# A change to a kernel

A Trainium2 kernel in Tile. Each change is traced through the code before it is run; then its result is given, and at the end why.

## The inputs

From the reference program:

~~~python
D_MODEL = 1024
BATCH = 1
SEQ = 512
DEPTH = 2
POOL_WINDOWS = (2, 4, 8, 16)
N_POOL_GROUPS = len(POOL_WINDOWS)
POOL_WIDTH = D_MODEL
POOL_GROUP = POOL_WIDTH // N_POOL_GROUPS
SSD_EXPAND = 2
SSD_INNER = SSD_EXPAND * D_MODEL
SSD_HEAD_DIM = 64
SSD_HEADS = SSD_INNER // SSD_HEAD_DIM
SSD_GROUPS = 4
SSD_HEADS_PER_GROUP = SSD_HEADS // SSD_GROUPS
SSD_STATE = 128
SSD_CONV = 5
SSD_CHUNK = 128
SSD_CONV_CH = SSD_INNER + 2 * SSD_GROUPS * SSD_STATE
N_BRANCHES = 2
D_FF = 2816
FFN_CONV = 3
ALPHA = (2 * DEPTH) ** 0.25
BETA = (8 * DEPTH) ** -0.25
LN_EPS = 1e-5
RMS_EPS = 1e-5
IN_SPLITS = (POOL_WIDTH, POOL_WIDTH + SSD_INNER, POOL_WIDTH + SSD_INNER + SSD_CONV_CH,
             POOL_WIDTH + SSD_INNER + SSD_CONV_CH + 2 * SSD_HEADS)
IN_COLS = IN_SPLITS[-1] + N_BRANCHES * D_MODEL
kernel_name = 'hybrid_pool_ssd_convffn_encoder'
_drawn_inputs = setup_inputs
def setup_inputs(seed: int = 0) -> dict:
    key = jax.random.key(seed)
    ks = jax.random.split(key, 21)
    nrm = lambda k, shp, sc: jax.random.normal(k, shp, jnp.float32) * sc
    L = DEPTH
    dt0 = jnp.exp(jax.random.uniform(ks[8], (L, 2, SSD_HEADS), jnp.float32,
                                     np.log(1e-3), np.log(1e-1)))
    return {
        'x': nrm(ks[0], (BATCH, SEQ, D_MODEL), 1.0),
        'w_in': nrm(ks[1], (L, D_MODEL, IN_COLS), D_MODEL ** -0.5),
        'pool_w': nrm(ks[2], (L, N_POOL_GROUPS, POOL_GROUP, POOL_GROUP), POOL_GROUP ** -0.5),
        'pool_scale': 1.0 + nrm(ks[3], (L, POOL_WIDTH), 0.02),
        'ssd_conv_w': nrm(ks[4], (L, SSD_CONV, SSD_CONV_CH), SSD_CONV ** -0.5),
        'ssd_conv_b': nrm(ks[5], (L, SSD_CONV_CH), 0.02),
        'a_log': jnp.log(jax.random.uniform(ks[6], (L, 2, SSD_HEADS), jnp.float32, 1.0, 16.0)),
        'dt_bias': dt0 + jnp.log(-jnp.expm1(-dt0)),
        'd_skip': 1.0 + nrm(ks[7], (L, SSD_HEADS), 0.02),
        'ssd_norm_g': 1.0 + nrm(ks[9], (L, SSD_INNER), 0.02),
        'w_ssd_proj': nrm(ks[10], (L, SSD_INNER, D_MODEL), SSD_INNER ** -0.5),
        'w_out': nrm(ks[11], (L, D_MODEL, D_MODEL), BETA * D_MODEL ** -0.5),
        'ln1_g': 1.0 + nrm(ks[12], (L, D_MODEL), 0.02),
        'ln1_b': nrm(ks[13], (L, D_MODEL), 0.02),
        'w_up': nrm(ks[14], (L, D_MODEL, 2 * D_FF), D_MODEL ** -0.5),
        'ffn_conv_w': nrm(ks[15], (L, FFN_CONV, 2 * D_FF), FFN_CONV ** -0.5),
        'ffn_conv_b': nrm(ks[16], (L, 2 * D_FF), 0.02),
        'w_down': nrm(ks[17], (L, D_FF, D_MODEL), BETA * D_FF ** -0.5),
        'ln2_g': 1.0 + nrm(ks[18], (L, D_MODEL), 0.02),
        'ln2_b': nrm(ks[19], (L, D_MODEL), 0.02),
    }
def setup_inputs(seed=0):
    import zlib
    import numpy as np
    out = dict(_drawn_inputs(seed))
    spreads = {}
    factors = {'pool_scale': 8.0,
     'ssd_conv_b': 6.519,
     'd_skip': 8.0,
     'ssd_norm_g': 8.0,
     'ffn_conv_b': 6.077}
    for name, (base, spread) in spreads.items():
        noise = np.random.default_rng([zlib.crc32(name.encode()), seed]).standard_normal(out[name].shape)
        drawn = base * np.exp(spread * noise) if base else spread * noise
        out[name] = __import__('jax').numpy.asarray(drawn.astype(out[name].dtype))
    for name, factor in factors.items():
        out[name] = (out[name] * factor).astype(out[name].dtype)
    return out
~~~

## The kernel

This version passes the check below. Parts that the changes do not touch are left out, as marked.

~~~python
from contextlib import ExitStack, nullcontext
from functools import partial
import concourse.bass as bass
import concourse.tile as tile
from concourse import mybir
from concourse.masks import make_identity
from concourse._compat import with_exitstack
F32 = mybir.dt.float32
F32R = mybir.dt.float32r
I32 = mybir.dt.int32
AF = mybir.ActivationFunctionType
ALU = mybir.AluOpType
PSUM = bass.MemoryType.PSUM
DRAM = bass.MemoryType.DRAM
P = 128
T = 512
D = 1024
KD = D // P
NCH = T // P
NL = 2
DFF = 2816
KF = DFF // P
ALPHA = (2 * NL) ** 0.25
EPS = 1e-5
WINDOWS = (2, 4, 8, 16)
OFF_Z = 1024
OFF_X = 3072
OFF_B = 5120
OFF_C = 5632
OFF_DT = 6144
OFF_G0 = 6208
OFF_G1 = 7232
NEG = -1.0e30
class WeightStream:
    def __init__(self, nc, tc, pool, plan, ahead, raw_bufs, bufs):
        self.nc, self.tc, self.pool = nc, tc, pool
        self.plan = plan
        self.subs = [(i, j) for i, r in enumerate(plan) for j in r["order"]]
        self.ahead = ahead
        self.raw_bufs, self.bufs = raw_bufs, bufs
        self.raw = {}
        self.done = {}
        self.next_raw = 0
        self.next_sub = 0
        self.pos = 0
        self.seq = []
        self.extra = {}
    def set_order(self, seq):
        self.seq = seq
    def _load(self, i):
        r = self.plan[i]
        raw = self.pool.tile([P, 2048], F32, tag="wraw", name=f"wraw{i}", bufs=self.raw_bufs)
        off = 0
        for src in r["srcs"]:
            _, a, b = src.shape
            self.nc.sync.dma_start(
                raw[:, off : off + a * b].rearrange("p (a b) -> p a b", a=a), src
            )
            off += a * b
        self.raw[i] = raw
    def load(self, n):
        while self.next_raw < n:
            self._load(self.next_raw)
            self.next_raw += 1
    def _split(self, s):
        i, view = self.seq[s]
        self.load(i + 1)
        src = view(self.raw[i])
        _, a, b = src.shape
        if s in self.extra:
            pool, bufs = self.extra[s]
        else:
            pool, bufs = self.pool, self.bufs
        h = pool.tile([P, 1024], F32R, tag="wh", name=f"wh{s}", bufs=bufs)
        l = pool.tile([P, 1024], F32R, tag="wl", name=f"wl{s}", bufs=bufs)
# ... lines 76 to 80 left out
    def fill(self, n):
        with self.tc.high_priority():
            while self.next_sub < min(n, len(self.seq)):
                self._split(self.next_sub)
                self.next_sub += 1
    def get(self, ahead=None):
        self.fill(self.pos + 1 + (self.ahead if ahead is None else ahead))
        r = self.done.pop(self.pos)
        self.pos += 1
        return r
class Job:
    def __init__(self, gen, ready):
        self.gen, self.ready, self.done = gen, ready, False
class Background:
    def __init__(self):
        self.jobs = []
        self.now = 0
    def spawn(self, gen, delay=0):
        job = Job(gen, self.now + delay)
        self.jobs.append(job)
        return job
    def tick(self):
        self.now += 1
        for job in list(self.jobs):
            if job.ready > self.now:
                continue
            try:
                wait = next(job.gen)
            except StopIteration:
                job.done = True
                self.jobs.remove(job)
                continue
            if wait:
                job.ready = self.now + wait
                return
    def finish(self, job):
        while not job.done:
            self.tick()
def weight_plan(l, w_in, pool_w, w_ssd_proj, w_out, w_up, w_down):
    raws, seq = [], []
    def rows(w, k0, k1, c0, c1):
        return w[l, k0 * P : k1 * P, c0:c1].rearrange("(k p) c -> p k c", p=P)
    def add(srcs, views):
        i = len(raws)
        raws.append({"srcs": srcs, "order": range(len(views))})
        return [(i, v) for v in views]
    def shaped(off, a, b):
        return lambda r: r[:, off : off + a * b].rearrange("p (a b) -> p a b", a=a)
    def cols(off, a, b, b0, b1):
        return lambda r: r[:, off : off + a * b].rearrange("p (a b) -> p a b", a=a)[:, :, b0:b1]
    def pair(w, c0):
        return add([rows(w, 0, KD, c0, c0 + 256)],
                   [cols(0, KD, 256, 0, 128), cols(0, KD, 256, 128, 256)])
    def ktiles(w, k0, k1, c0, n):
        return add([rows(w, k0, k1, c0, c0 + n)],
                   [shaped((k - k0) * n, 1024 // n, n) for k in range(k0, k1, 1024 // n)])
    def ssdp(g):
        r = []
        for half in range(2):
            c0 = half * 512
            r += add([rows(w_ssd_proj, 4 * g, 4 * g + 4, c0, c0 + 512)],
                     [cols(0, 4, 512, 0, 256), cols(0, 4, 512, 256, 512)])
        return r
    def bc(g):
        return add([rows(w_in, 0, KD, OFF_B + g * P, OFF_B + (g + 1) * P),
                    rows(w_in, 0, KD, OFF_C + g * P, OFF_C + (g + 1) * P)],
                   [shaped(0, KD, P), shaped(KD * P, KD, P)])
    def unit(u):
        return pair(w_in, OFF_X + 256 * u) + ktiles(w_in, 0, KD, OFF_Z + 256 * u, 256)
    def pooled(g):
        r = pair(w_in, 256 * g)
        r += pair(w_in, OFF_G0 + 256 * g)
        r += add([pool_w[l, g].rearrange("(k p) c -> p k c", p=P)], [shaped(0, 2, 256)])
        return r
    def gated(g):
        return pair(w_in, OFF_G1 + 256 * g)
    def tokens(w, kn):
        r = []
        for half in range(2):
            for k in range(0, kn, 4):
                r += ktiles(w, k, min(k + 4, kn), half * 512, 512)
        return r
    seq += add([rows(w_in, 0, KD, OFF_DT, OFF_DT + 64)], [shaped(0, KD, 64)])
    for g in range(4):
        seq += bc(g) + unit(2 * g) + unit(2 * g + 1)
        if g == 1:
            seq += pooled(0)
        if g > 0:
            seq += ssdp(g - 1)
    seq += pooled(1) + gated(0) + ssdp(3) + gated(1)
    for g in (2, 3):
        seq += pooled(g) + gated(g)
    seq += tokens(w_out, KD)
    for j in range(0, KF, 2):
        a = pair(w_up, j * P)
        b = pair(w_up, DFF + j * P)
        seq += [a[0], b[0], a[1], b[1]]
    seq += tokens(w_down, KF)
    return raws, seq
@with_exitstack
def tile_hybrid_pool_ssd_convffn_encoder(
    ctx: ExitStack,
    tc: tile.TileContext,
    x: bass.AP,
    w_in: bass.AP,
    pool_w: bass.AP,
    pool_scale: bass.AP,
# ... lines 188 to 204 left out
):
# ... lines 206 to 208 left out
    base = ctx.enter_context(tc.tile_pool(name="base", bufs=1))
    psa = ctx.enter_context(tc.tile_pool(name="psa", bufs=4, space=PSUM))
    psb = ctx.enter_context(tc.tile_pool(name="psb", bufs=4, space=PSUM))
    dram = ctx.enter_context(tc.tile_pool(name="dram", bufs=1, space=DRAM))
    def bank_a(name):
        return psa.tile([P, 512], F32, tag="a", name=name)
    def bank_b(name):
        return psb.tile([P, 512], F32, tag="b", name=name)
    ident = base.tile([P, P], F32, name="ident")
    make_identity(nc, ident)
    ones = base.tile([P, P], F32, name="ones")
    nc.gpsimd.memset(ones, 1.0)
    def triangle(name, pattern_step, channel, base_value):
        t = base.tile([P, P], F32, name=name)
        nc.gpsimd.affine_select(
            out=t, in_=ones, pattern=[[pattern_step, P]], compare_op=ALU.is_ge, fill=0.0,
            base=base_value, channel_multiplier=channel,
        )
        return t
    tri_f = triangle("tri_f", 1, -1, 0)
    tri_b = triangle("tri_b", -1, 1, 0)
    after = triangle("after", -1, 1, -1)
    before = triangle("before", 1, -1, -1)
    ctx.enter_context(tc.manual_schedule(engines={mybir.EngineType.PE}))
    raws, seq = [], []
# ... lines 234 to 237 left out
    wpool = ctx.enter_context(tc.tile_pool(name="wpool", bufs=1))
    ws = WeightStream(nc, tc, wpool, raws, 2, 2, 3)
    ws.set_order(seq)
    xts = {}
    def new_xt(tag):
        xts["h"] = base.tile([P, KD, T], F32R, tag="xth", name=f"xth{tag}")
        xts["l"] = base.tile([P, KD, T], F32R, tag="xtl", name=f"xtl{tag}")
    def mm3(ps, ah, al, bh, bl, first, last):
        nc.tensor.matmul(ps, lhsT=ah, rhs=bh, start=first, stop=False)
        nc.tensor.matmul(ps, lhsT=ah, rhs=bl, start=False, stop=False)
        nc.tensor.matmul(ps, lhsT=al, rhs=bh, start=False, stop=last)
    def transpose_x(c, k0, xc, tag):
        ps = bank_b(f"xtp{tag}_{c}_{k0}")
# ... lines 251 to 262 left out
    def queue_transposes(c, xc, tag):
        for k0 in (0, 4):
            xq.append(partial(transpose_x, c, k0, xc, tag))
    def param_rows(name, srcs):
        t = small.tile([P, P], F32, tag=name, name=f"{name}c")
        o = 0
        for s in srcs:
            nc.gpsimd.dma_start(t[o : o + s.shape[0], :], s)
            o += s.shape[0]
        return t, o
    def columns(tn):
        t, n = tn
        ps = bank_b("colp")
        nc.tensor.transpose(ps[:, :n], t[:n, :], ident[:n, :n])
        nc.vector.tensor_copy(t[:, :n], ps[:, :n])
    small = ctx.enter_context(tc.tile_pool(name="small", bufs=1))
    acd = [dram.tile([64, T], F32, name=f"acd{l}") for l in range(NL)]
    xsp = dram.tile([T, D], F32, name="xsp")
    bg = Background()
    xq = []
    def feature_tiles(name, n):
        tiles = []
        for i in range(n):
            wh, wl = ws.get()
            ps = bank_a(f"{name}{i}")
            for k in range(KD):
                mm3(ps[: wh.shape[2], :], wh[:, k, :], wl[:, k, :], xts["h"][:, k, :],
                    xts["l"][:, k, :], k == 0, k == KD - 1)
                if k % 2:
                    bg.tick()
            tiles.append(ps)
        return tiles
    def first_tiles(name, n, fresh=False):
        tiles = [bank_a(f"{name}{i}") for i in range(n)]
        def transpose_to(left):
            while len(xq) > left:
                done = xq.pop(0)()
            return done
        got = [ws.get(0)] if fresh else []
# ... lines 302 to 305 left out
        for t0, before in (
            (0, {(0, n - 1): 4, (1, n - 2): 2, (1, n - 1): 1}), (256, {(0, n - 1): 0})
        ):
# ... lines 309 to 319 left out
    def conv(dst, ps, taps, bias):
        mid = len(taps) // 2
        nc.scalar.activation(dst, ps, AF.Identity, bias=bias, scale=taps[mid])
        for j, tap in enumerate(taps):
            s = j - mid
            if s == 0:
                continue
            o0, o1 = max(0, -s), T - max(0, s)
            nc.vector.scalar_tensor_tensor(
                dst[:, o0:o1], ps[:, o0 + s : o1 + s], tap, dst[:, o0:o1],
                op0=ALU.mult, op1=ALU.add,
            )
    def rsqrt(pool, v, name):
        n = v.shape[1]
        i = pool.tile([P, n], I32, tag="rsi", name=f"rsi{name}", bufs=2)
        t = pool.tile([P, n], F32, tag="rst", name=f"rst{name}", bufs=2)
        nc.vector.tensor_scalar(i, v.bitcast(I32), 1, None, op0=ALU.arith_shift_right)
        nc.vector.tensor_scalar(i, i, -1.0, float(0x5F3759DF), op0=ALU.mult, op1=ALU.add)
        y = i.bitcast(F32)
        for _ in range(3):
            nc.vector.tensor_tensor(t, y, y, op=ALU.mult)
            nc.vector.scalar_tensor_tensor(t, t, -0.5, v, op0=ALU.mult, op1=ALU.mult)
            nc.vector.scalar_tensor_tensor(y, t, 1.5, y, op0=ALU.add, op1=ALU.mult)
        return y
    def token_projection(l, name, src_h, src_l, kn, xcs, lnp, gt, bt, finish, final=False):
        sts = []
        for c in range(NCH):
            n = 4 if final and c == NCH - 1 else 2
            sts.append(lnp.tile([P, n, 6], F32, tag=f"st{c}", name=f"st{name}{c}"))
        eps = lnp.tile([P, 1], F32, tag="eps", name=f"eps{name}")
        nc.vector.memset(eps, EPS)
        warm = lnp.tile([P, 1], F32, tag="warm", name=f"warm{name}")
        def root(c, mv):
            v = mv[:, 1:2]
            r = lnp.tile([P, 3], F32, tag="root", name=f"root{name}{c}", bufs=2)
            y, t = r[:, 0:1], r[:, 1:2]
            nc.scalar.activation(t, v, AF.Sqrt, bias=eps)
            nc.vector.reciprocal(y, t)
            nc.vector.tensor_scalar(v, v, EPS, y, op0=ALU.add, op1=ALU.mult)
            nc.vector.tensor_scalar(t, v, y, -0.5, op0=ALU.mult, op1=ALU.mult)
            nc.vector.scalar_tensor_tensor(y, t, 1.5, y, op0=ALU.add, op1=ALU.mult)
            return y
        def pieces(half, c):
            if final and half == 1 and c == NCH - 1:
                return [slice(0, 256), slice(256, 512)]
            return [slice(0, 512)]
        def project(half, c, k, wh, wl, cols=None):
            s = slice(c * P, (c + 1) * P)
            for p in cols or pieces(half, c):
                ps = banks[c] if p.start == 0 else extra_bank
                mm3(ps[:, p], src_h[k][:, s], src_l[k][:, s], wh[:, p], wl[:, p],
                    k == 0, k == kn - 1)
        def residual(c, half, cols, ps):
            c0, c1 = half * 512 + cols.start, half * 512 + cols.stop
            xs = xcs[c][:, c0:c1]
            nc.vector.scalar_tensor_tensor(
                xs, xs, ALPHA, ps[:, cols], op0=ALU.mult, op1=ALU.add
            )
            n = D // sts[c].shape[1]
            for o in range(c0, c1, n):
                nc.vector.bn_stats(sts[c][:, o // n, :], xcs[c][:, o : o + n])
# ... lines 381 to 384 left out
        for half in range(2):
# ... lines 386 to 398 left out
            for c in range(NCH):
# ... lines 400 to 414 left out
                with tc.high_priority():
                    xc = xcs[c]
                    mv = lnp.tile([P, 2], F32, tag="mv", name=f"mv{name}{c}", bufs=2)
# ... lines 418 to 438 left out
    xip = xin_ctx.enter_context(tc.tile_pool(name="xip", bufs=1, side="right"))
    with tc.high_priority():
        for c in range(NCH):
            xc = xip.tile([P, D], F32, tag=f"x{c}", name=f"xi{c}")
# ... lines 443 to 446 left out
    edge = base.tile([P, 4, 2, 8], F32, name="edge")
    for gi, w in enumerate(WINDOWS):
        half = w // 2
        for t in range(half):
            nc.gpsimd.memset(edge[:, gi, 0, t : t + 1], 1.0 / (t + half))
            nc.gpsimd.memset(edge[:, gi, 1, t : t + 1], 1.0 / (w - t))
    for l in range(NL):
        fw = ffn_conv_w[l].rearrange("j (t p) -> (j t) p", p=P)
# ... lines 455 to 462 left out
        pcw, pcb, pf0, pf1 = [t for t, _ in prows]
        dtb = small.tile([P, 64], F32, tag="dtb", name=f"dtb{l}")
        nc.gpsimd.dma_start(dtb, dt_bias[l].rearrange("d h -> (d h)").partition_broadcast(P))
        nea = small.tile([P, 64], F32, tag="nea", name=f"nea{l}")
        nc.gpsimd.dma_start(nea, a_log[l].rearrange("d h -> (d h)").partition_broadcast(P))
        dsk = small.tile([P, 32], F32, tag="dsk", name=f"dsk{l}")
        nc.gpsimd.dma_start(dsk, d_skip[l].partition_broadcast(P))
        def xbc_taps(ft):
            return [pcw[:, j * 24 + ft : j * 24 + ft + 1] for j in range(5)]
        def xbc_bias(ft):
            return pcb[:, ft : ft + 1]
        mix = ExitStack()
        accp = mix.enter_context(tc.tile_pool(name=f"accp{l}", bufs=1))
        acc = accp.tile([P, KD, T], F32, name=f"acc{l}")
        dt_ctx = ExitStack()
        ssd_ctx = ExitStack()
        sp = ssd_ctx.enter_context(tc.tile_pool(name=f"sp{l}", bufs=1))
        def conv_silu(ps, ft, name, tag="cv", bufs=2):
            cv = sp.tile([P, T], F32, tag=tag, name=name, bufs=bufs)
            conv(cv, ps, xbc_taps(ft), xbc_bias(ft))
            nc.scalar.activation(cv, cv, AF.Silu)
            return cv
        def transpose_tokens(src, name):
            ps = bank_b(name)
            for c in range(NCH):
                nc.tensor.transpose(
                    ps[:, c * P : (c + 1) * P], src[:, c * P : (c + 1) * P], ident
                )
            return ps.rearrange("p (c n) -> p c n", c=NCH)
        grp = {}
        def make_bc(g, tiles):
            bt = conv_silu(tiles[0], 16 + g, f"bt{l}_{g}")
            ct = sp.tile([P, T], F32, tag="ct", name=f"ct{l}_{g}", bufs=2)
            conv(ct, tiles[1], xbc_taps(20 + g), xbc_bias(20 + g))
            nc.scalar.activation(ct, ct, AF.Silu)
            return bg.spawn(bc_job(g, bt, ct), 10)
        def bc_job(g, bt, ct):
            btok = sp.tile([P, NCH, P], F32, tag="btok", name=f"btok{l}_{g}", bufs=2)
            nc.scalar.copy(btok, transpose_tokens(bt, f"btp{l}_{g}"))
            yield 1
            ps = bank_b(f"scp{l}_{g}")
            for c in range(NCH):
                s = slice(c * P, (c + 1) * P)
                nc.tensor.matmul(ps[:, s], lhsT=bt[:, s], rhs=ct[:, s], start=True, stop=True)
            sct = sp.tile([P, T], F32, tag="sct", name=f"sct{l}_{g}", bufs=2)
            nc.scalar.copy(sct, ps)
            yield 1
            grp[g] = (ct, btok, sct)
        dts = {}
        def dt_job(ps):
            raw = dtp.tile([64, T], F32, tag="dtraw", name=f"dtraw{l}")
# ... lines 514 to 521 left out
            def t(name, keep=False):
                if keep:
                    return small.tile(shp, F32, tag=name, name=f"{name}{l}")
                return dtp.tile(shp, F32, tag=name, name=f"{name}{l}")
            v = t("dtv")
            nc.vector.tensor_tensor(
                v, pt[:, :256].rearrange("p (c h) -> p c h", c=NCH),
                dtb[:, None, :].broadcast_to(shp), op=ALU.add,
            )
            e = t("dte")
            nc.vector.scalar_tensor_tensor(e, v, -1.0, v, op0=ALU.mult, op1=ALU.min)
            nc.scalar.activation(e, e, AF.Exp)
            den = t("dtd")
            nc.vector.tensor_scalar(den, e, 2.0, None, op0=ALU.add)
            nc.vector.reciprocal(den, den)
            s = t("dts")
# ... lines 538 to 542 left out
            for n in (13, 11, 9, 7, 5, 3):
                nc.vector.scalar_tensor_tensor(
                    p, p, 1.0 / n, q, op0=ALU.add, op1=ALU.mult
                )
            nc.vector.scalar_tensor_tensor(p, p, 1.0, s, op0=ALU.add, op1=ALU.mult)
# ... lines 548 to 562 left out
            rows = dtp.tile([64, T], F32, tag="acr", name=f"acr{l}")
# ... lines 564 to 571 left out
            pcv = pc[:, :256].rearrange("p (c h) -> p c h", c=NCH)
            ef = t("ef", True)
            nc.scalar.activation(ef, pcv, AF.Exp)
            lnd = t("lnd")
            nc.vector.tensor_scalar(lnd, dt, 1.0e-37, None, op0=ALU.max)
            nc.scalar.activation(lnd, lnd, AF.Ln)
            nac = t("nac", True)
            nc.vector.tensor_tensor(nac, lnd, pcv, op=ALU.subtract)
            yield 3
            pw = bank_b(f"wstp{l}")
            for d, tri in ((0, after), (1, before)):
                nc.tensor.matmul(
                    pw[:, d * 128 : (d + 1) * 128].rearrange("p (c h) -> p c h", c=NCH),
                    lhsT=tri, rhs=adt[:, :, d * 32 : (d + 1) * 32], start=True, stop=True,
                )
            wst = t("wst", True)
            nc.scalar.activation(
                wst.rearrange("p c (d h) -> p d c h", d=2),
# ... lines 590 to 594 left out
            nc.tensor.matmul(
                po[:, :256], lhsT=ones, rhs=adt.rearrange("p c h -> p (c h)"),
                start=True, stop=True,
            )
            pov = po[:, :256].rearrange("p (c h) -> p c h", c=NCH)
            tot = small.tile([P, 2, 2, 32], F32, tag="tot", name=f"tot{l}")
# ... lines 601 to 606 left out
        zst = {}
        def x_job(u, i, cv, xtok):
            nc.scalar.copy(
                xtok[:, :, i * P : (i + 1) * P], transpose_tokens(cv, f"xt{l}_{u}_{i}")
            )
            yield 1
        def unit(u):
            nm = f"{l}_{u}"
            xtok = sp.tile([P, NCH, 256], F32, tag="xtok", name=f"xtok{nm}", bufs=2)
            xjobs = []
            for i in range(2):
                (xps,) = feature_tiles(f"xp{nm}_{i}_", 1)
                cv = conv_silu(xps, 2 * u + i, f"xc{nm}_{i}")
                xjobs.append(bg.spawn(x_job(u, i, cv, xtok), 11))
            zs = sp.tile([P, NCH, 256], F32, tag="zs", name=f"zs{nm}", bufs=3)
            wz = [ws.get() for _ in range(2)]
            for cc in range(2):
                ps = bank_a(f"zp{nm}_{cc}")
                for ci in range(2):
                    c = 2 * cc + ci
                    s = slice(c * P, (c + 1) * P)
                    for k in range(KD):
                        wh, wl = wz[k // 4]
                        mm3(ps[:, ci * 256 : (ci + 1) * 256], xts["h"][:, k, s], xts["l"][:, k, s],
                            wh[:, k % 4, :], wl[:, k % 4, :], k == 0, k == KD - 1)
                        if k % 4 == 3:
                            bg.tick()
                nc.scalar.activation(
                    zs[:, 2 * cc : 2 * cc + 2, :],
                    ps.rearrange("p (c n) -> p c n", c=2), AF.Silu,
                )
            return bg.spawn(unit_job(u, xtok, zs, xjobs), 1)
        ytiles = {}
        heads_done = [0]
        def heads_job():
            while not dts:
                yield 0
            nac = dts["nac"]
            ms = {}
            def decay(h):
                m = sp.tile([P, 2, T], F32, tag="m", name=f"m{l}_{h}", bufs=3)
                nc.scalar.dma_start(
                    m, acd[l].rearrange("(d h) t -> d h t", d=2)[:, h, :].partition_broadcast(P)
                )
                for d in range(2):
                    mv = m[:, d].rearrange("p (c t) -> p c t", c=NCH)
                    nc.gpsimd.affine_select(
                        out=mv, in_=mv, pattern=[[0, NCH], [1 - 2 * d, P]],
                        compare_op=ALU.is_ge, fill=NEG, base=0, channel_multiplier=2 * d - 1,
                    )
                    for c in range(NCH):
                        mc = m[:, d, c * P : (c + 1) * P]
                        col = d * 32 + h
                        nc.scalar.activation(mc, mc, AF.Exp, bias=nac[:, c, col : col + 1])
                nc.vector.tensor_tensor(m[:, 0], m[:, 0], m[:, 1], op=ALU.add)
                ms[h] = (m, bg.now)
            for h in range(3):
                decay(h)
            for h in range(32):
                u, hh = h // 4, h % 4
                m, start = ms.pop(h)
                while u // 2 not in grp or u not in ytiles or bg.now < start + (6 if h else 7):
                    yield 0
                nc.vector.tensor_tensor(m[:, 0], m[:, 0], grp[u // 2][2], op=ALU.mult)
                yield 2
                xtok, y = ytiles[u]
                ps = bank_b(f"ydp{l}_{h}")
                for c in range(NCH):
                    for q in range(2):
                        t0 = c * P + q * 64
                        nc.tensor.matmul(
                            ps[q * 64 : (q + 1) * 64, c * 64 : (c + 1) * 64],
                            lhsT=m[:, 0, t0 : t0 + 64],
                            rhs=xtok[:, c, hh * 64 : (hh + 1) * 64], start=True, stop=True,
                        )
                yv = y[:, :, hh * 64 : (hh + 1) * 64]
                nc.vector.tensor_tensor(
                    yv, yv, ps[:, :256].rearrange("p (c q) -> p c q", c=NCH), op=ALU.add
                )
                heads_done[0] = h + 1
                if h + 3 < 32:
                    decay(h + 3)
                yield 1
        def unit_job(u, xtok, zs, xjobs):
            nm = f"{l}_{u}"
            g = u // 2
            while not (dts and g in grp and all(j.done for j in xjobs)):
                yield 0
            ct, btok, sct = grp[g]
            ef, nac, wst, tot = dts["ef"], dts["nac"], dts["wst"], dts["tot"]
            def hb(tile_, c0, c1, d, h0=4 * u, nh=4):
                return tile_[:, c0:c1, d * 32 + h0 : d * 32 + h0 + nh][:, :, :, None].broadcast_to(
                    [P, c1 - c0, nh, 64]
                )
            def h4(ap):
                return ap.rearrange("p c (h q) -> p c h q", q=64)
            xw = sp.tile([P, 2, 3, 256], F32, tag="xw", name=f"xw{nm}")
            for d in range(2):
                nc.gpsimd.tensor_tensor(
                    h4(xw[:, d]), h4(xtok[:, d : d + 3, :]), hb(wst, d, d + 3, d), op=ALU.mult
                )
            while u and u - 1 not in zst:
                yield 0
            y = sp.tile([P, NCH, 256], F32, tag="y", name=f"y{nm}")
            nc.gpsimd.tensor_tensor(
                h4(y), h4(xtok),
                dsk[:, None, 4 * u : 4 * u + 4][:, :, :, None].broadcast_to([P, NCH, 4, 64]),
                op=ALU.mult,
            )
            ytiles[u] = (xtok, y)
            yield 4
            st = {}
            for i in range(1, 4):
                ps = bank_b(f"stp{nm}_{i}")
                for d, c in ((0, i - 1), (1, 4 - i)):
                    nc.tensor.matmul(
                        ps[:, d * 256 : (d + 1) * 256], lhsT=btok[:, c, :],
                        rhs=xw[:, d, c - d, :], start=True, stop=True,
                    )
                s_new = sp.tile([P, 512], F32, tag="st", name=f"s{nm}_{i}", bufs=3)
                if i == 1:
                    nc.scalar.copy(s_new, ps)
                else:
                    nc.gpsimd.tensor_tensor(
                        s_new.rearrange("p (d h q) -> p d h q", d=2, q=64),
# ... lines 732 to 735 left out
                    )
                    nc.vector.tensor_tensor(s_new, s_new, ps, op=ALU.add)
                st[i] = s_new
                yield 1
            yield 4
            for c in (1, 2, 0, 3):
                ps = bank_b(f"yop{nm}_{c}")
                yo = sp.tile([P, 2, 256], F32, tag="yo", name=f"yo{nm}_{c}", bufs=2)
                for d in range(2):
                    i = c if d == 0 else 3 - c
                    if i == 0:
                        continue
                    nc.tensor.matmul(
                        ps[:, d * 256 : (d + 1) * 256], lhsT=ct[:, c * P : (c + 1) * P],
                        rhs=st[i][:, d * 256 : (d + 1) * 256], start=True, stop=True,
                    )
                d0, d1 = (1 if c == 0 else 0), (1 if c == 3 else 2)
                efv = ef[:, c, :].rearrange("p (d h) -> p d h", d=2)
                nc.vector.tensor_tensor(
# ... lines 755 to 757 left out
                        [P, d1 - d0, 4, 64]),
                    op=ALU.mult,
                )
                for d in range(d0, d1):
                    nc.gpsimd.tensor_tensor(y[:, c, :], y[:, c, :], yo[:, d, :], op=ALU.add)
                yield 1
            while heads_done[0] < 4 * u + 4:
                yield 0
            nc.vector.tensor_tensor(zs, zs, y, op=ALU.mult)
            zst[u] = zs
            if u % 2:
                yield from norm(g, *new_yt(g))
        def norm(g, yth, ytl):
            ss = sp.tile([P, NCH, 2], F32, tag="ss", name=f"ss{l}_{g}", bufs=2)
            for i in range(2):
                for c in range(NCH):
                    sq = sp.tile([P, 256], F32, tag="yo", name=f"sq{l}_{g}_{i}_{c}", bufs=2)
# ... lines 775 to 777 left out
            rs = sp.tile([P, NCH], F32, tag="rs", name=f"rs{l}_{g}", bufs=2)
            nc.vector.tensor_tensor(rs, ss[:, :, 0], ss[:, :, 1], op=ALU.add)
            nc.vector.tensor_scalar(rs, rs, 1.0 / 512.0, EPS, op0=ALU.mult, op1=ALU.add)
            rs = rsqrt(sp, rs, f"{l}_{g}")
            for i in range(2):
                zs = zst[2 * g + i]
                for c in range(NCH):
                    nc.vector.tensor_scalar(
                        zs[:, c, :], zs[:, c, :], rs[:, c : c + 1], None, op0=ALU.mult
                    )
            yield 12
            for i in range(2):
                zs = zst[2 * g + i]
                for j in range(2):
                    f = 2 * i + j
                    ps = bank_b(f"ytp{l}_{g}_{f}")
                    for c in range(NCH):
                        nc.tensor.transpose(
                            ps[:, c * P : (c + 1) * P], zs[:, c, j * P : (j + 1) * P], ident
                        )
                    gc = 24 + 4 * g + f
# ... lines 799 to 804 left out
        def ssd_project(g, yth, ytl):
            for j2 in range(4):
                wh, wl = ws.get()
                for ji in range(2):
                    j = 2 * j2 + ji
                    ps = bank_a(f"spp{l}_{g}_{j}")
                    for k in range(4):
                        s = slice(ji * P, (ji + 1) * P)
                        mm3(ps, wh[:, k, s], wl[:, k, s], yth[:, k, :], ytl[:, k, :],
                            k == 0, k == 3)
                        if k % 2:
                            bg.tick()
                    if g == 0:
                        nc.scalar.copy(acc[:, j, :], ps)
                    else:
                        nc.vector.tensor_tensor(acc[:, j, :], acc[:, j, :], ps, op=ALU.add)
        yts = {}
        def new_yt(g):
            pool = accp
            yts[g] = (
                pool.tile([P, 4, T], F32R, tag="yth", name=f"yth{l}_{g}"),
                pool.tile([P, 4, T], F32R, tag="ytl", name=f"ytl{l}_{g}"),
            )
            return yts[g]
        def pooling(g):
            w = WINDOWS[g]
            half = w // 2
            ups = feature_tiles(f"up{l}_{g}_", 2)
            ph, pl = [], []
            for i in range(2):
                nm = f"{l}_{g}_{i}"
                u = pp.tile([P, T + 16], F32, tag="u", name=f"u{nm}", bufs=1)
                nc.vector.memset(u[:, 0:8], 0.0)
                nc.vector.memset(u[:, T + 8 : T + 16], 0.0)
                nc.scalar.copy(u[:, 8 : T + 8], ups[i])
                s = pp.tile([P, T + 16], F32, tag="us", name=f"us{nm}", bufs=1)
                src, n, span = u, T + 16, 1
                while span < w:
                    n -= span
                    nc.vector.tensor_tensor(s[:, :n], src[:, :n], src[:, span : span + n], op=ALU.add)
                    src, span = s, span * 2
                win = s[:, 8 - half : 8 - half + T]
                pd = pp.tile([P, T], F32, tag="pd", name=f"pd{nm}", bufs=1)
                uc = u[:, 8 : T + 8]
                nc.vector.scalar_tensor_tensor(
                    pd, win, 1.0 / w, uc, op0=ALU.mult, op1=ALU.subtract
                )
                for e, t0 in ((0, 0), (1, T - half)):
                    nc.vector.tensor_tensor(
                        pd[:, t0 : t0 + half], win[:, t0 : t0 + half], edge[:, g, e, :half],
                        op=ALU.mult,
                    )
                    nc.vector.tensor_tensor(
                        pd[:, t0 : t0 + half], pd[:, t0 : t0 + half], uc[:, t0 : t0 + half],
                        op=ALU.subtract,
                    )
                h = pp.tile([P, T], F32R, tag="ph", name=f"ph{nm}", bufs=2)
                lo = pp.tile([P, T], F32R, tag="pl", name=f"pl{nm}", bufs=2)
                nc.scalar.copy(h, pd)
                nc.vector.tensor_tensor(lo, pd, h, op=ALU.subtract)
                ph.append(h)
                pl.append(lo)
            gp = []
            for j in range(2):
                (gps,) = feature_tiles(f"g0p{l}_{g}_{j}", 1)
                t = pp.tile([P, T], F32, tag="gp", name=f"gp{l}_{g}_{j}", bufs=4)
                nc.scalar.activation(t, gps, AF.Sigmoid)
                gp.append(t)
            wh, wl = ws.get()
            pps = []
            for j in range(2):
                ps = bank_a(f"pop{l}_{g}_{j}")
                for k in range(2):
                    s = slice(j * P, (j + 1) * P)
                    mm3(ps, wh[:, k, s], wl[:, k, s], ph[k], pl[k], k == 0, k == 1)
                bg.tick()
                pps.append(ps)
            for j in range(2):
                pc = 40 + 2 * g + j
# ... lines 884 to 887 left out
        def gate1(g):
            g1 = []
            for j in range(2):
                (gps,) = feature_tiles(f"g1p{l}_{g}_{j}", 1)
                t = pp.tile([P, T], F32, tag="g1", name=f"g1{l}_{g}_{j}", bufs=2)
                nc.scalar.activation(t, gps, AF.Sigmoid)
                g1.append(t)
            return g1
        ujobs = []
        for g in range(4):
            if g == 0:
# ... lines 899 to 901 left out
                if l == 0:
                    xin_ctx.close()
                else:
                    xctx.close()
                dtp = dt_ctx.enter_context(
                    tc.tile_pool(name=f"dtp{l}", bufs=1, side="right"))
                dt_ready = bg.spawn(dt_job(t3[0]))
                bg.spawn(heads_job())
                bg.tick()
                make_bc(0, t3[1:])
            else:
                make_bc(g, feature_tiles(f"bc{l}_{g}_", 2))
            ujobs.append(unit(2 * g))
            ujobs.append(unit(2 * g + 1))
            if g == 0:
                bg.finish(dt_ready)
                pp_ctx = ExitStack()
                pp = pp_ctx.enter_context(tc.tile_pool(name=f"pp{l}", bufs=1, side="right"))
            if g == 1:
                p0 = pooling(0)
            if g > 0:
                bg.finish(ujobs[2 * g - 1])
                ssd_project(g - 1, *yts[g - 1])
        mh, ml = [], []
        def merge(g, gp, g1):
            for i in range(2):
                j = 2 * g + i
                nc.gpsimd.tensor_tensor(g1[i], g1[i], acc[:, j, :], op=ALU.mult)
                nc.vector.tensor_tensor(g1[i], g1[i], gp[i], op=ALU.add)
                h = mp.tile([P, T], F32R, tag=f"mh{j}", name=f"mh{l}_{j}")
                lo = mp.tile([P, T], F32R, tag=f"ml{j}", name=f"ml{l}_{j}")
                nc.scalar.copy(h, g1[i])
                nc.vector.tensor_tensor(lo, g1[i], h, op=ALU.subtract)
                mh.append(h)
                ml.append(lo)
        p1 = pooling(1)
        g10 = gate1(0)
        bg.finish(ujobs[7])
        ssd_ctx.close()
        mp = mix.enter_context(tc.tile_pool(name=f"mp{l}", bufs=1))
# ... lines 942 to 949 left out
        xp = xctx.enter_context(tc.tile_pool(name=f"xp{l}", bufs=1, side="right"))
        xcs = []
        xsrc = x_in if l == 0 else xsp
        for c in range(NCH):
            xc = xp.tile([P, D], F32, tag=f"x{c}", name=f"x{l}_{c}")
            nc.gpsimd.dma_start(xc, xsrc[c * P : (c + 1) * P, :])
            xcs.append(xc)
        def bcast(pool, name, src):
            t = pool.tile([P, D], F32, tag=name, name=f"{name}{l}")
            nc.gpsimd.dma_start(t, src.partition_broadcast(P))
            return t
        g1t, b1t = bcast(mp, "lng", ln1_g[l]), bcast(mp, "lnb", ln1_b[l])
# ... lines 962 to 968 left out
        fp = ffn.enter_context(tc.tile_pool(name=f"fp{l}", bufs=1))
        ft_ctx = ExitStack()
        ft = ft_ctx.enter_context(tc.tile_pool(name=f"ft{l}", bufs=2))
        ah, al = [], []
        def ffn_taps(i):
            r = [pf0[:, i : i + 1], pf0[:, 44 + i : 45 + i], pf1[:, i : i + 1]]
            return r, pf1[:, 44 + i : 45 + i]
        first = first_tiles(f"fu{l}_", 3)
        for j in range(KF):
# ... lines 978 to 985 left out
            cg = ft.tile([P, T], F32, tag="cg", name=f"cg{l}_{j}")
            cv = ft.tile([P, T], F32, tag="cvv", name=f"cvv{l}_{j}")
# ... lines 988 to 991 left out
            h = fp.tile([P, T], F32R, tag=f"ah{j}", name=f"ah{l}_{j}")
            lo = fp.tile([P, T], F32R, tag=f"al{j}", name=f"al{l}_{j}")
# ... lines 994 to 998 left out
        lnp = ffn.enter_context(tc.tile_pool(name=f"lnp{l}", bufs=1))
# ... lines 1000 to 1002 left out
        def finish(c, xc):
            rows = slice(c * P, (c + 1) * P)
            if l == NL - 1:
                nc.sync.dma_start(y_out[rows, :512], xc[:, :512])
                q = nc.scalar if c == NCH - 1 else nc.sync
                q.dma_start(y_out[rows, 512:], xc[:, 512:])
            else:
                nc.sync.dma_start(xsp[rows, :], xc)
                queue_transposes(c, xc, f"f{l}")
# ... lines 1012 to 1014 left out
_INS = ['x', 'w_in', 'pool_w', 'pool_scale', 'ssd_conv_w', 'ssd_conv_b', 'a_log', 'dt_bias',
        'd_skip', 'ssd_norm_g', 'w_ssd_proj', 'w_out', 'ln1_g', 'ln1_b', 'w_up', 'ffn_conv_w',
        'ffn_conv_b', 'w_down', 'ln2_g', 'ln2_b']
_OUTS = [((1, 512, 1024), 'float32')]
def kernel(**inputs):
# ... lines 1020 to 1026 left out
    for name in _INS:
        a = _np.ascontiguousarray(inputs[name])
        arrays[f"in_{name}_dram"] = a
        args.append(nc.dram_tensor(f"in_{name}_dram", a.shape, _mybir.dt.from_np(a.dtype), kind="ExternalInput").ap())
    for i, (shape, dtype) in enumerate(_OUTS):
        dt = _mybir.dt.from_np(_np.dtype(dtype))
        args.append(nc.dram_tensor(f"out_{i}_dram", shape, dt, kind="ExternalOutput").ap())
# ... lines 1034 to 1036 left out
    got = tuple(r.results[0][f"out_{i}_dram"] for i in range(len(_OUTS)))
    return got[0]
~~~

## The check

Each version is built for the chip and then run in the instruction-level simulator with its race detector on. The run must end, and the outputs must be finite and agree with the reference within bounds. A version can fail by a data race, a semaphore race, a deadlock, NaN or inf, wrong values, a read of memory that it has not written, or a refusal by the build. The simulator fills memory that was never written with NaN and refuses most reads of bytes that still belong to an earlier tile. Tile gives a tile its slot at its first write; tiles of one tag take their slots in the order in which the code first writes them, while other ready work may be reordered; a deadlock over slots is found when the kernel is built.

## Change 1, to the kernel above

~~~diff
--- before.py
+++ after.py
@@ -95,9 +95,9 @@
     def __init__(self):
         self.jobs = []
         self.now = 0
-    def spawn(self, gen, delay=0):
+    def spawn(self, gen, delay=0, first=False):
         job = Job(gen, self.now + delay)
-        self.jobs.append(job)
+        self.jobs.insert(0 if first else len(self.jobs), job)
         return job
     def tick(self):
         self.now += 1
@@ -145,8 +145,10 @@
         return add([rows(w_in, 0, KD, OFF_B + g * P, OFF_B + (g + 1) * P),
                     rows(w_in, 0, KD, OFF_C + g * P, OFF_C + (g + 1) * P)],
                    [shaped(0, KD, P), shaped(KD * P, KD, P)])
-    def unit(u):
-        return pair(w_in, OFF_X + 256 * u) + ktiles(w_in, 0, KD, OFF_Z + 256 * u, 256)
+    def xunit(u):
+        return pair(w_in, OFF_X + 256 * u)
+    def zgroup(g):
+        return [s for k in (0, 4) for s in ktiles(w_in, k, k + 4, OFF_Z + 512 * g, 512)]
     def pooled(g):
         r = pair(w_in, 256 * g)
         r += pair(w_in, OFF_G0 + 256 * g)
@@ -162,7 +164,7 @@
         return r
     seq += add([rows(w_in, 0, KD, OFF_DT, OFF_DT + 64)], [shaped(0, KD, 64)])
     for g in range(4):
-        seq += bc(g) + unit(2 * g) + unit(2 * g + 1)
+        seq += bc(g) + xunit(2 * g) + zgroup(g) + xunit(2 * g + 1)
         if g == 1:
             seq += pooled(0)
         if g > 0:
@@ -495,7 +497,7 @@
             ct = sp.tile([P, T], F32, tag="ct", name=f"ct{l}_{g}", bufs=2)
             conv(ct, tiles[1], xbc_taps(20 + g), xbc_bias(20 + g))
             nc.scalar.activation(ct, ct, AF.Silu)
-            return bg.spawn(bc_job(g, bt, ct), 10)
+            return bg.spawn(bc_job(g, bt, ct), 7, True)
         def bc_job(g, bt, ct):
             btok = sp.tile([P, NCH, P], F32, tag="btok", name=f"btok{l}_{g}", bufs=2)
             nc.scalar.copy(btok, transpose_tokens(bt, f"btp{l}_{g}"))
@@ -610,32 +612,40 @@
                 xtok[:, :, i * P : (i + 1) * P], transpose_tokens(cv, f"xt{l}_{u}_{i}")
             )
             yield 1
-        def unit(u):
+        zs_of = {}
+        def x_unit(u):
             nm = f"{l}_{u}"
             xtok = sp.tile([P, NCH, 256], F32, tag="xtok", name=f"xtok{nm}", bufs=2)
             xjobs = []
             for i in range(2):
                 (xps,) = feature_tiles(f"xp{nm}_{i}_", 1)
                 cv = conv_silu(xps, 2 * u + i, f"xc{nm}_{i}")
-                xjobs.append(bg.spawn(x_job(u, i, cv, xtok), 11))
-            zs = sp.tile([P, NCH, 256], F32, tag="zs", name=f"zs{nm}", bufs=3)
-            wz = [ws.get() for _ in range(2)]
-            for cc in range(2):
-                ps = bank_a(f"zp{nm}_{cc}")
-                for ci in range(2):
-                    c = 2 * cc + ci
-                    s = slice(c * P, (c + 1) * P)
-                    for k in range(KD):
-                        wh, wl = wz[k // 4]
-                        mm3(ps[:, ci * 256 : (ci + 1) * 256], xts["h"][:, k, s], xts["l"][:, k, s],
-                            wh[:, k % 4, :], wl[:, k % 4, :], k == 0, k == KD - 1)
-                        if k % 4 == 3:
+                xjobs.append(bg.spawn(x_job(u, i, cv, xtok), 11, True))
+            return bg.spawn(unit_job(u, xtok, xjobs), 1)
+        def z_group(g):
+            zg = sp.tile([P, NCH, 512], F32, tag="zs", name=f"zs{l}_{g}", bufs=2)
+            banks = [bank_a(f"zp{l}_{g}_{c}") for c in range(NCH)]
+            def product(c, k, wh, wl, kk):
+                s = slice(c * P, (c + 1) * P)
+                mm3(banks[c], xts["h"][:, k, s], xts["l"][:, k, s],
+                    wh[:, kk, :], wl[:, kk, :], k == 0, k == KD - 1)
+            for b in range(2):
+                wh, wl = ws.get()
+                for kk in range(2):
+                    for c in range(NCH):
+                        product(c, 2 * b + kk, wh, wl, kk)
+                        if c % 2:
                             bg.tick()
-                nc.scalar.activation(
-                    zs[:, 2 * cc : 2 * cc + 2, :],
-                    ps.rearrange("p (c n) -> p c n", c=2), AF.Silu,
-                )
-            return bg.spawn(unit_job(u, xtok, zs, xjobs), 1)
+            got = [ws.get(1) for _ in range(2)]
+            for c in range(NCH):
+                for b in range(2):
+                    wh, wl = got[b]
+                    for kk in range(2):
+                        product(c, 4 + 2 * b + kk, wh, wl, kk)
+                    bg.tick()
+                nc.scalar.activation(zg[:, c, :], banks[c], AF.Silu)
+            for i in range(2):
+                zs_of[2 * g + i] = zg[:, :, i * 256 : (i + 1) * 256]
         ytiles = {}
         heads_done = [0]
         def heads_job():
@@ -644,21 +654,20 @@
             nac = dts["nac"]
             ms = {}
             def decay(h):
-                m = sp.tile([P, 2, T], F32, tag="m", name=f"m{l}_{h}", bufs=3)
-                nc.scalar.dma_start(
-                    m, acd[l].rearrange("(d h) t -> d h t", d=2)[:, h, :].partition_broadcast(P)
-                )
-                for d in range(2):
-                    mv = m[:, d].rearrange("p (c t) -> p c t", c=NCH)
+                m = sp.tile([P, T], F32, tag="m", name=f"m{l}_{h}", bufs=3)
+                mb = sp.tile([P, T], F32, tag="mb", name=f"mb{l}_{h}", bufs=2)
+                for d, t in enumerate((m, mb)):
+                    col = d * 32 + h
+                    nc.scalar.dma_start(t, acd[l][col : col + 1, :].partition_broadcast(P))
+                    mv = t.rearrange("p (c t) -> p c t", c=NCH)
                     nc.gpsimd.affine_select(
                         out=mv, in_=mv, pattern=[[0, NCH], [1 - 2 * d, P]],
                         compare_op=ALU.is_ge, fill=NEG, base=0, channel_multiplier=2 * d - 1,
                     )
                     for c in range(NCH):
-                        mc = m[:, d, c * P : (c + 1) * P]
-                        col = d * 32 + h
+                        mc = t[:, c * P : (c + 1) * P]
                         nc.scalar.activation(mc, mc, AF.Exp, bias=nac[:, c, col : col + 1])
-                nc.vector.tensor_tensor(m[:, 0], m[:, 0], m[:, 1], op=ALU.add)
+                nc.vector.tensor_tensor(m, m, mb, op=ALU.add)
                 ms[h] = (m, bg.now)
             for h in range(3):
                 decay(h)
@@ -667,7 +676,7 @@
                 m, start = ms.pop(h)
                 while u // 2 not in grp or u not in ytiles or bg.now < start + (6 if h else 7):
                     yield 0
-                nc.vector.tensor_tensor(m[:, 0], m[:, 0], grp[u // 2][2], op=ALU.mult)
+                nc.vector.tensor_tensor(m, m, grp[u // 2][2], op=ALU.mult)
                 yield 2
                 xtok, y = ytiles[u]
                 ps = bank_b(f"ydp{l}_{h}")
@@ -676,7 +685,7 @@
                         t0 = c * P + q * 64
                         nc.tensor.matmul(
                             ps[q * 64 : (q + 1) * 64, c * 64 : (c + 1) * 64],
-                            lhsT=m[:, 0, t0 : t0 + 64],
+                            lhsT=m[:, t0 : t0 + 64],
                             rhs=xtok[:, c, hh * 64 : (hh + 1) * 64], start=True, stop=True,
                         )
                 yv = y[:, :, hh * 64 : (hh + 1) * 64]
@@ -687,7 +696,7 @@
                 if h + 3 < 32:
                     decay(h + 3)
                 yield 1
-        def unit_job(u, xtok, zs, xjobs):
+        def unit_job(u, xtok, xjobs):
             nm = f"{l}_{u}"
             g = u // 2
             while not (dts and g in grp and all(j.done for j in xjobs)):
@@ -761,8 +770,9 @@
                 for d in range(d0, d1):
                     nc.gpsimd.tensor_tensor(y[:, c, :], y[:, c, :], yo[:, d, :], op=ALU.add)
                 yield 1
-            while heads_done[0] < 4 * u + 4:
+            while heads_done[0] < 4 * u + 4 or u not in zs_of:
                 yield 0
+            zs = zs_of[u]
             nc.vector.tensor_tensor(zs, zs, y, op=ALU.mult)
             zst[u] = zs
             if u % 2:
@@ -843,19 +853,20 @@
                     n -= span
                     nc.vector.tensor_tensor(s[:, :n], src[:, :n], src[:, span : span + n], op=ALU.add)
                     src, span = s, span * 2
-                win = s[:, 8 - half : 8 - half + T]
-                pd = pp.tile([P, T], F32, tag="pd", name=f"pd{nm}", bufs=1)
+                win = pd = s[:, 8 - half : 8 - half + T]
+                ends = pp.tile([P, 2, 8], F32, tag="ends", name=f"ends{nm}", bufs=1)
                 uc = u[:, 8 : T + 8]
+                for e, t0 in ((0, 0), (1, T - half)):
+                    nc.vector.tensor_tensor(
+                        ends[:, e, :half], win[:, t0 : t0 + half], edge[:, g, e, :half],
+                        op=ALU.mult,
+                    )
                 nc.vector.scalar_tensor_tensor(
                     pd, win, 1.0 / w, uc, op0=ALU.mult, op1=ALU.subtract
                 )
                 for e, t0 in ((0, 0), (1, T - half)):
                     nc.vector.tensor_tensor(
-                        pd[:, t0 : t0 + half], win[:, t0 : t0 + half], edge[:, g, e, :half],
-                        op=ALU.mult,
-                    )
-                    nc.vector.tensor_tensor(
-                        pd[:, t0 : t0 + half], pd[:, t0 : t0 + half], uc[:, t0 : t0 + half],
+                        pd[:, t0 : t0 + half], ends[:, e, :half], uc[:, t0 : t0 + half],
                         op=ALU.subtract,
                     )
                 h = pp.tile([P, T], F32R, tag="ph", name=f"ph{nm}", bufs=2)
@@ -911,8 +922,9 @@
                 make_bc(0, t3[1:])
             else:
                 make_bc(g, feature_tiles(f"bc{l}_{g}_", 2))
-            ujobs.append(unit(2 * g))
-            ujobs.append(unit(2 * g + 1))
+            ujobs.append(x_unit(2 * g))
+            z_group(g)
+            ujobs.append(x_unit(2 * g + 1))
             if g == 0:
                 bg.finish(dt_ready)
                 pp_ctx = ExitStack()
~~~

### Trace

1. Hunks in diff order.
- `spawn(..., first=False)`: a job may go to the list front.
- `weight_plan`: `unit` splits into `xunit` and `zgroup`, with order `bc, xunit(2g), zgroup, xunit(2g+1)`.
- `make_bc`: delay 10 becomes 7, at the front.
- `unit` becomes `x_unit` plus `z_group`. Tag `zs` goes from `[P,4,256]`×3 to `[P,4,512]`×2, four `psa` banks are open at once, and x jobs go to the front.
- `decay`: `m [P,2,T]`×3 becomes `m [P,T]`×3 plus `mb [P,T]`×2, with two DMAs from rows of `acd`.
- `heads_job`: `m[:, 0]` becomes `m`.
- `unit_job`: takes `zs` from `zs_of`.
- `pooling`: `pd` aliases the window inside `s`; new tag `ends`.
- Main loop: `x_unit`, `z_group`, `x_unit`.

2. Weight order. `ktiles(w_in, k, k+4, OFF_Z+512*g, 512)` loads 4×512 = 2048 columns, exactly one `wraw`, and gives two `[P,2,512]` views. The four views hold k = 0,1 / 2,3 / 4,5 / 6,7. `product` uses `2*b+kk`, then `4+2*b+kk`: 0..7 in the same order. The callers consume bc, x, four z, x, matching `seq`. The last group is the same; `pooled` and `ssdp` keep their places.

3. Could the `wh`/`wl` ring (3 slots) deadlock? Call the z subs 0..3. `get()` at 0 fills to 2, and sub 2 takes the slot of the last x sub, whose matmuls are already written. `get()` at 1 fills 3 into sub 0's slot, after b=0's products. `get(1)` at 2 fills nothing new; `get(1)` at 3 fills sub 4 into sub 1's slot, after b=1's products. Subs 5 and 6 are asked for by the next `x_unit`, after the last product. No slot awaits a matmul written later. Raws go in order with two slots, each used up by its splits. `_split` is partly left out, but its input shape is one that `tokens` already uses.

4. PSUM groups. Each `banks[c]` is one 512-column bank with one group: start at k=0, stop at k=7, interleaved only across different banks. The Trainium skill's page on PSUM confines `first_mm` to the bank it writes, so no group clears another's bits. The ticks inside use `bank_b`.

5. Four `psa` banks at once: can PE stall on a bank whose release needs later PE work? On entry, `xp(2g,1)` is held until its conv writes `cv`. Tag `cv` has two slots, in order `bt(g)`, `xc(2g,0)`, `xc(2g,1)`; the last needs `bt`'s readers, the matmuls of `bc_job`. With make_bc at tick N, the job is ready at N+7, transposes there, yields 1, and writes the `scp` matmuls at N+8. The two x features take ticks N+1..N+8, and the N+8 tick comes before the second `conv_silu`. So those readers are already in PE order. Being at the list front, no ordinary job can take those ticks.

6. Earlier `cv` slots, going from g=0 to g=1, counting from make_bc(0): x_unit(0) 1–8, z 9–20, x_unit(1) 21–28, bc(1) 29–36, x_unit(2) 37–44. `bt(1)` after 36 needs `xc(1,0)`, read at 24+11 = 35. `xc(2,0)` after 40 needs `xc(1,1)`, read at 39. `xc(2,1)` after 44 needs `bt(1)`: ready 43, matmuls 44. Each reader comes in time; later group boundaries add ticks from `ssd_project`.

7. Slot reuse of `zs`. `z_group(g+2)` takes the slot of group g, whose last readers are norm(g)'s transposes. `bg.finish(ujobs[2*g-1])` at iteration g+1 finishes unit 2g+1, so they are written before z_group(g+2). Closed.

8. `xtok`, two slots. Unit 2's first copy is at about tick 51; unit 0's heads need about 12 ticks from about 28–35, so they precede it. Unit 3's first copy at about 71 follows unit 1's heads. Should they come later, the copies wait with at most two `psb` banks held, leaving two for the heads' matmuls, so PE can go on. `dt_job` is partly left out, so the exact margin cannot be fixed, but no cycle appears.

9. Can `unit_job` wait for ever on `u not in zs_of`? `z_group(g)` sets both units during its call, before any `finish` that needs them. `zs` is then a `[P,4,256]` view, matching `y`; norm's `zs[:, c, :]` and transpose slices hold.

10. `yth`/`ytl`, one slot each. Could norm(g) be written during `ssd_project(g-1)`? Unit 2g+1 is reached only through the `zst` chain after unit 2g, then pays its yields, its heads and `yield 12`; the projection has 16 ticks. No.

11. `decay`. Row `col = d*32 + h` equals the old `(d h)` row, and the bias column is the same. `mb`'s readers all sit in its own `decay`, so two slots suffice; m(h)'s matmuls precede `decay(h+3)`. One question stays: `acd[l][col : col + 1, :].partition_broadcast(P)` may carry a unit dim, `[P,1,T]`, against `t [P,T]`. The element count and order agree; whether the builder objects to a unit dim is not shown.

12. `pooling`. `ends` takes `win*edge` before the in-place `scalar_tensor_tensor` overwrites `win`; that op reads and writes identical addresses. The ends then become `ends - uc`, the old formula. `half` ≤ 8 fits `[2,8]`. `s` is fully computed first, for w=2 too.

13. Space at the peak, in bytes: base 36096, wpool 40960, small 6272, accp 32768, sp 71840, pp 24768, sum 212704. The usable space is about 208 KiB. The change adds 2048 to sp, takes 2048 from pp and adds 64, so it fits narrowly even with the tiny tiles rounded to 32 bytes (+96). Before `pp` opens, the right side holds 16 KiB of x tiles or `dtp`, whose visible tiles are smaller than `pp`.

14. Weighing. No printed line yields a fault. The riskiest new access is the four-bank `z_group` on PE's fixed order, closed by `bg.spawn(bc_job(g, bt, ct), 7, True)`, which puts `bt`'s last readers ahead of it. The remaining doubts are the unit dim in the broadcast and the narrow space margin. The forecast is a pass.

Verdict before the run: it passes the check (chance of passing: 77 in 100).

### Result

The version passed the check. It also gave the right result on a Trainium2 chip.

## Why change 1 passed

A near version deadlocked:

~~~text
DeadlockException: Deadlock detected!
Tile pcwc_8009 (needed by I-8010, InstDMACopy from kernel.py::272) is waiting for a slot of tag 'pcw' of pool 'small' (bufs=1); all of that tag's slots are held by pcwc_141.
Tile pcbc_8011 (needed by I-8012, InstDMACopy from kernel.py::272) is waiting for a slot of tag 'pcb' of pool 'small' (bufs=1); all of that tag's slots are held by pcbc_143.
Tile pf0c_8015 (needed by I-8016, InstDMACopy from kernel.py::272) is waiting for a slot of tag 'pf0' of pool 'small' (bufs=1); all of that tag's slots are held by pf0c_147.
[cut]
~~~

From that version to this one:

~~~diff
--- before.py
+++ after.py
@@ -96,7 +96,7 @@
         self.jobs = []
         self.now = 0
-    def spawn(self, gen, delay=0):
+    def spawn(self, gen, delay=0, first=False):
         job = Job(gen, self.now + delay)
-        self.jobs.append(job)
+        self.jobs.insert(0 if first else len(self.jobs), job)
         return job
     def tick(self):
@@ -146,6 +146,6 @@
                     rows(w_in, 0, KD, OFF_C + g * P, OFF_C + (g + 1) * P)],
                    [shaped(0, KD, P), shaped(KD * P, KD, P)])
-    def xgroup(g):
-        return pair(w_in, OFF_X + 512 * g) + pair(w_in, OFF_X + 512 * g + 256)
+    def xunit(u):
+        return pair(w_in, OFF_X + 256 * u)
     def zgroup(g):
         return [s for k in (0, 4) for s in ktiles(w_in, k, k + 4, OFF_Z + 512 * g, 512)]
@@ -165,5 +165,5 @@
     seq += add([rows(w_in, 0, KD, OFF_DT, OFF_DT + 64)], [shaped(0, KD, 64)])
     for g in range(4):
-        seq += bc(g) + xgroup(g) + zgroup(g)
+        seq += bc(g) + xunit(2 * g) + zgroup(g) + xunit(2 * g + 1)
         if g == 1:
             seq += pooled(0)
@@ -498,5 +498,5 @@
             conv(ct, tiles[1], xbc_taps(20 + g), xbc_bias(20 + g))
             nc.scalar.activation(ct, ct, AF.Silu)
-            return bg.spawn(bc_job(g, bt, ct), 10)
+            return bg.spawn(bc_job(g, bt, ct), 7, True)
         def bc_job(g, bt, ct):
             btok = sp.tile([P, NCH, P], F32, tag="btok", name=f"btok{l}_{g}", bufs=2)
@@ -621,5 +621,5 @@
                 (xps,) = feature_tiles(f"xp{nm}_{i}_", 1)
                 cv = conv_silu(xps, 2 * u + i, f"xc{nm}_{i}")
-                xjobs.append(bg.spawn(x_job(u, i, cv, xtok), 11))
+                xjobs.append(bg.spawn(x_job(u, i, cv, xtok), 11, True))
             return bg.spawn(unit_job(u, xtok, xjobs), 1)
         def z_group(g):
@@ -924,6 +924,6 @@
                 make_bc(g, feature_tiles(f"bc{l}_{g}_", 2))
             ujobs.append(x_unit(2 * g))
+            z_group(g)
             ujobs.append(x_unit(2 * g + 1))
-            z_group(g)
             if g == 0:
                 bg.finish(dt_ready)
~~~

The tightest place is `z_group`: its first k=0 round writes all four `psa` banks, on a tensor engine with fixed order. A conv still waiting for a `cv` slot keeps one of those banks.

Here `xp(2g,1)`'s conv needs `bt(g)`'s slot. `bg.spawn(bc_job(g, bt, ct), 7, True)` writes `bt`'s transposes at tick N+7 and its matmuls at N+8, the last tick before that conv. `z_group` starts after them.

In the near version both x units preceded `z_group(g)`. `xp(2g+1,1)`'s conv, after N+16, needs the slot of `xc(2g,1)`. Its `x_job`, spawned at N+8 with delay 11, transposes no earlier than N+19. `z_group`'s fourth bank is first written before tick N+18. So bank waits for conv, conv for slot, slot for transposes standing later on the tensor engine.

The printed message names only `pcwc_8009`, `pcbc_8011` and `pf0c_8015` waiting for `pcwc_141` and its like; it is cut. Likely these are layer 1's parameter tiles waiting for layer 0's, whose conv readers are stuck. Moving `z_group(g)` alone, with delay 10, would leave `bt`'s reads at N+10 and N+11, again too late (not run).

The deciding rule, that slots and fixed engine order must form no cycle, comes from the code and the stated build check.

The trace in hindsight. The forecast was right. Step 5 decided it, with step 6 extending the count to the next group; the order that step 6 finds holds, though its tick numbers do not. Step 13 recounts to 212704 against about 208 KiB.

Step 6 is false in its count. `z_group` ticks 8 times in its first loop and 8 times in its second, 16 and not 12, so z takes ticks 9–24 and every later number is four too low: the reads fall at 39 and 43, before the convs after 40 and 44, and `bt(1)` is ready at 47 with its matmuls at 48. The margins and the conclusion of step 6 stay the same. Step 8's ticks 51 and 71 inherit the error and become about 55 and 79, which only adds room.

Step 8 rested partly on the left-out `dt_job` and an estimate of bank use. Step 3 rested on the left-out `_split`, and step 13 took the left-out `dtp` tiles by their visible part. The result settles, for build and run, step 11's doubt about the unit dim of `acd[l][col : col + 1, :].partition_broadcast(P)`, step 13's narrow margin and step 8's order.

To carry over. When a change opens every bank of a PSUM tag at once on an engine with fixed order, count the ticks to each background read that frees the slot awaited by a bank's evacuation, and check that it is written before the first use of the last bank.
